# A change to a kernel

A Trainium2 kernel in Tile. Each change is traced through the code before it is run; then its result is given, and at the end why.

## The inputs

From the reference program:

~~~python
D_MODEL = 1024
BATCH = 1
SEQ = 1024
DEPTH = 2
N_MEM = 256
N_EVEN = (DEPTH + 1) // 2
N_ODD = DEPTH // 2
MIX_WIDTH = D_MODEL
EPS = 1e-6
MLA_HEADS = 8
MLA_NOPE = 64
MLA_ROPE = 32
MLA_V = 64
MLA_Q_RANK = 256
MLA_KV_RANK = 128
ROPE_THETA = 10000.0
Q_BLOCK = 128
GLA_HEADS = 4
GLA_DK = 64
GLA_DV = 128
GLA_GATE_RANK = 16
GLA_TAU = 16.0
GLA_CHUNK = 64
MLSTM_HEADS = 4
MLSTM_DH = MIX_WIDTH // MLSTM_HEADS
MLSTM_CONV = 4
MLSTM_CHUNK = 64
XATTN_HEADS = 4
XATTN_DH = D_MODEL // XATTN_HEADS
D_FF = 4 * D_MODEL
EVEN_SPLITS = (MLA_Q_RANK, MLA_KV_RANK, MLA_ROPE, GLA_HEADS * GLA_DK, GLA_HEADS * GLA_DK,
               GLA_HEADS * GLA_DV, GLA_GATE_RANK, GLA_HEADS * GLA_DV)
EVEN_IN = sum(EVEN_SPLITS)
EVEN_OUT = MLA_HEADS * MLA_V + GLA_HEADS * GLA_DV
kernel_name = "hybrid_mla_gla_mlstm_sandwich_trunk"
~~~

The reference program's inputs, by name, type and shape:

~~~text
x: float32 [1, 1024, 1024]
mem: float32 [1, 256, 1024]
positions: int32 [1, 1024]
g_mix_pre: float32 [2, 1024]
g_mix_post: float32 [2, 1024]
g_xattn_pre: float32 [2, 1024]
g_xattn_post: float32 [2, 1024]
g_mem: float32 [2, 1024]
g_ffn_pre: float32 [2, 1024]
g_ffn_post: float32 [2, 1024]
ev_w_in: float32 [1, 1024, 1968]
ev_g_q: float32 [1, 256]
ev_w_uq: float32 [1, 256, 768]
ev_g_kv: float32 [1, 128]
ev_w_ukv: float32 [1, 128, 1024]
ev_w_gate: float32 [1, 16, 256]
ev_b_gate: float32 [1, 256]
ev_g_gla: float32 [1, 128]
ev_w_out: float32 [1, 1024, 1024]
od_w_in: float32 [1, 1024, 2048]
od_conv_w: float32 [1, 4, 1024]
od_conv_b: float32 [1, 1024]
od_w_q: float32 [1, 4, 256, 256]
od_w_k: float32 [1, 4, 256, 256]
od_w_v: float32 [1, 4, 256, 256]
od_w_gates: float32 [1, 3072, 8]
od_b_gates: float32 [1, 8]
od_g_hnorm: float32 [1, 1024]
od_skip: float32 [1, 1024]
od_w_out: float32 [1, 1024, 1024]
xa_w_q: float32 [2, 1024, 1024]
xa_w_k: float32 [2, 1024, 1024]
xa_w_v: float32 [2, 1024, 1024]
xa_w_o: float32 [2, 1024, 1024]
ffn_w1: float32 [2, 1024, 4096]
ffn_w2: float32 [2, 4096, 1024]
~~~

## The kernel

This version passes the check below. Parts that the changes do not touch are left out, as marked.

~~~python
import math
from contextlib import ExitStack, contextmanager
import concourse.bass as bass
import concourse.tile as tile
from concourse import mybir
F32 = mybir.dt.float32
F32R = mybir.dt.float32r
I32 = mybir.dt.int32
U8 = mybir.dt.uint8
AF = mybir.ActivationFunctionType
ALU = mybir.AluOpType
AX = mybir.AxisListType
P = 128
D = 1024
S = 1024
NT = S // P
HALF = 512
EPS = 1e-6
NEG = -1.0e30
LEVELS = (64, 32, 16, 8, 4, 2, 1)
STAGES = ("mem", "mix0", "xa0", "ffn0", "mix1", "xa1", "ffn1")
UNITS = 45
RAW = 3
SIDE = (1, 3, 5, 7, 9, 11, 13)
def half_cols(half):
    return slice(half * HALF, half * HALF + HALF)
def tok_cols(i):
    return slice((i % 4) * P, (i % 4) * P + P)
class Stream:
    def __init__(self, k, srcs, ahead, lo_eng="dve"):
        self.k, self.srcs, self.ahead, self.lo_eng = k, list(srcs), ahead, lo_eng
        self.got, self.n = [], 0
    def fill(self, upto):
        while len(self.got) < min(upto, len(self.srcs)):
            self.got.append(self.k.fetch(self.srcs[len(self.got)], self.lo_eng))
    def next(self):
        self.fill(self.n + 1 + self.ahead)
        r = self.got[self.n]
        self.got[self.n] = None
        self.n += 1
        return r
class Trunk:
    def __init__(self, tc, T, out, stages=STAGES):
        self.tc, self.nc, self.T, self.out = tc, tc.nc, T, out
        self.stages = stages
    def u(self, shape, dt=F32, name="u"):
        return self.up.tile(shape, dt, tag="u", name=name)
    def sm(self, shape, dt=F32, name="s", bufs=2):
        return self.sp.tile(shape, dt, tag=name, name=name, bufs=bufs)
    def t2(self):
        return self.sm([P, 512], name="t2", bufs=3)
    def p1(self, name="p1"):
        return self.pp1.tile([P, 512], F32, tag="p1", name=name)
    def p2(self, name="p2"):
        return self.pp2.tile([P, 2, 512], F32, tag="p2", name=name)
    def parts(self, shape, name):
        return self.u(shape, F32R, name + "h"), self.u(shape, F32R, name + "l")
    @contextmanager
    def psum(self, n1, n2):
        PS = bass.MemoryType.PSUM
        with ExitStack() as es:
            if n1:
                self.pp1 = es.enter_context(self.tc.tile_pool(name=f"ps1_{self.npool}", bufs=n1, space=PS, reuse_waits="tile"))
            if n2:
                self.pp2 = es.enter_context(self.tc.tile_pool(name=f"ps2_{self.npool}", bufs=n2, space=PS, reuse_waits="tile"))
            self.npool += 1
            yield
    def const(self, name):
        src = self.T[name]
        t = self.cp.tile(list(src.shape), F32, name="c_" + name)
        self.nc.sync.dma_start(t, src)
        return t
    def dram(self, name, shape):
        return self.dp.tile(shape, F32, tag=name, name=name)
    def split(self, hi, lo, src, hi_eng="act", lo_eng="dve"):
        nc = self.nc
        if hi_eng == "act":
            nc.scalar.activation(hi, src, AF.Copy)
        elif hi_eng == "dve":
            nc.vector.tensor_copy(hi, src)
        else:
            nc.gpsimd.tensor_copy(hi, src)
        e = nc.vector if lo_eng == "dve" else nc.gpsimd
        e.tensor_tensor(lo, src, hi.bitcast(F32), ALU.subtract)
    def acc3(self, out, terms):
        n = len(terms)
        for i, ((lh, ll), (rh, rl)) in enumerate(terms):
            self.nc.tensor.matmul(out, lh, rh, start=i == 0, stop=False)
            self.nc.tensor.matmul(out, lh, rl, start=False, stop=False)
            self.nc.tensor.matmul(out, ll, rh, start=False, stop=i == n - 1)
    def fetch(self, src, lo_eng="dve"):
        raw = self.rp.tile([P, 1024], F32, tag="raw", name="raw")
        self.nc.sync.dma_start(raw, src)
        hi, lo = self.parts([P, 1024], "w")
        self.split(hi, lo, raw, "act", lo_eng)
        return hi, lo
    def stream_of(self, sub):
        T, l = self.T, int(sub[-1])
        if sub[:2] == "xa":
            return Stream(self, [T["xa_w_q"][l, j] for j in range(8)], 1)
        if sub[:3] == "ffn":
            return Stream(self, [T["ffn_w1" if k == "u" else "ffn_w2"][l, j] for k, j in self.ffn_order()], 3)
        if l == 0:
            return Stream(self, [T["w_in0"][j] for j in (4, 5, 6, 7, 0)] + [T["w_gvr"][j] for j in range(8)] + [T["w_in0"][j] for j in (1, 2, 3)], 3)
        return Stream(self, [T["w_in1"][j] for j in range(16)], 2)
    def prefetch(self, n):
        if self.after is not None:
            self.W = self.stream_of(self.after)
            self.W.fill(n)
    def take(self, sub):
        W = self.W or self.stream_of(sub)
        self.W = None
        return W
    def rstd(self, dst, src):
        self.nc.gpsimd.tensor_scalar(dst, src, EPS, None, ALU.add)
        self.nc.gpsimd.tensor_tensor(dst, dst, self.mhalf[:dst.shape[0], :dst.shape[-1]], ALU.pow)
    def bcast_row(self, row):
        return row.broadcast_to([P, row.shape[-1]])
    def load_gain(self, row):
        g = self.u([P, D], F32, "gain")
        self.nc.sync.dma_start(g, self.bcast_row(row))
        return g
    def hn_tiles(self, half):
        if self.hn[half] is None:
            self.hn[half] = [self.parts([P, 2, HALF], "hn") for _ in range(4)]
    def hn_rhs(self, k, half):
        h, l = self.hn[half][k // 2]
        return h[:, k % 2, :], l[:, k % 2, :]
    def hn_lhs(self, k, i):
        h, l = self.hn[i // 4][k // 2]
        return h[:, k % 2, tok_cols(i)], l[:, k % 2, tok_cols(i)]
    def transpose_hn(self, hn, i):
        nc = self.nc
        self.hn_tiles(i // 4)
        for g in range(2):
            ps = self.p1("tp")
            for q in range(4):
                k = 4 * g + q
                nc.tensor.transpose(ps[:, q * P:(q + 1) * P], hn[:, k * P:(k + 1) * P], self.ident)
            v = ps.rearrange("p (a c) -> p a c", c=P)
            for q in range(2):
                h, l = self.hn[i // 4][2 * g + q]
                self.split(h[:, :, tok_cols(i)], l[:, :, tok_cols(i)], v[:, 2 * q:2 * q + 2, :])
    def norm_pre(self, h, gpre, hn=None):
        nc = self.nc
        st = self.sm([P, 2], name="st", bufs=6)
        hn = self.u([P, D], F32, "hn") if hn is None else hn
        nc.scalar.activation(hn, h, AF.Square, scale=1.0 / 32, accum_out=st[:, 0:1])
        self.rstd(st[:, 1:2], st[:, 0:1])
        nc.vector.scalar_tensor_tensor(hn, h, st[:, 1:2], gpre, ALU.mult, ALU.mult)
        return hn
    def open_tail(self):
        self.hn = [None, None]
        return [None if g is None else self.load_gain(g) for g in self.g_rows]
    def tail(self, i, y, gpost, gpre):
        nc = self.nc
        st = self.sm([P, 2], name="st", bufs=6)
# ... lines 158 to 169 left out
    def flush(self, keep=0):
        while len(self.late) > keep:
            self.late.pop(0)()
    def side(self, n=1):
        for _ in range(n):
            if self.memory is not None and next(self.memory, None) is None:
                self.memory = None
    def out_proj(self, ops, ws):
        ps = self.p2("op")
# ... lines 179 to 190 left out
    def feature_major(self, w, half, name):
        ps = self.p1(name)
        self.acc3(ps, [(tuple(x[:, k * P:(k + 1) * P] for x in w), self.hn_rhs(k, half)) for k in range(8)])
        return ps
    def logsig(self, dst, src, bias, tmp):
        nc = self.nc
        nc.scalar.activation(tmp, src, AF.Abs, bias=bias)
        nc.scalar.activation(tmp, tmp, AF.Exp, scale=-1.0)
        nc.scalar.activation(tmp, tmp, AF.Ln, bias=1.0)
        nc.vector.tensor_scalar(dst, src, bias, 0.0, ALU.add, ALU.min)
        nc.gpsimd.tensor_tensor(dst, dst, tmp, ALU.subtract)
    def silu(self, dst, src, tmp):
        nc = self.nc
        nc.vector.tensor_scalar(tmp, src, -80.0, None, ALU.max)
        nc.scalar.activation(tmp, tmp, AF.Exp, scale=-1.0)
        nc.scalar.activation(tmp, tmp, AF.Ln, bias=1.0)
        nc.scalar.activation(tmp, tmp, AF.Exp, scale=-1.0)
        nc.vector.tensor_tensor(dst, src, tmp, ALU.mult)
    def run(self):
        tc = self.tc
        self.npool, self.W, self.late = 0, None, []
        with tc.tile_pool(name="const", bufs=1) as self.cp, \
             tc.tile_pool(name="small", bufs=2) as self.sp, \
             tc.tile_pool(name="units", bufs=UNITS) as self.up, \
             tc.tile_pool(name="raw", bufs=RAW) as self.rp, \
             tc.tile_pool(name="dram", bufs=1, space=bass.MemoryType.DRAM) as self.dp:
            self.body()
    def body(self):
        nc, T = self.nc, self.T
        st = self.stages
        subs = [s for s in st if s != "mem"]
        hs = [T["x"]] + [self.dram(f"h{j}", [S, D]) for j in range(len(subs) - 1)] + [self.out]
        names = {"mix": ("g_mix_pre", "g_mix_post"), "xa": ("g_xattn_pre", "g_xattn_post"), "ffn": ("g_ffn_pre", "g_ffn_post")}
        def gain(sub, post):
            return T[names[sub[:-1]][post]][int(sub[-1]):int(sub[-1]) + 1, :]
        self.ident = self.const("ident")
        self.mhalf = self.cp.tile([P, 8], F32, name="mhalf")
        nc.gpsimd.memset(self.mhalf, -0.5)
        self.eps = self.cp.tile([P, 1], F32, name="eps")
        nc.gpsimd.memset(self.eps, EPS)
        self.hn = [None, None]
        self.after = subs[0]
        if "mix0" not in st:
            nc.scalar.preload_act_table_set("natural_log_exp_and_others")
        with self.psum(4, 2):
            gpre = []
            def norm_x(i):
                if not gpre:
                    gpre.append(self.load_gain(gain(subs[0], 0)))
                h = self.u([P, D], F32, "h")
                nc.sync.dma_start(h, T["x"][i * P:(i + 1) * P, :])
                self.transpose_hn(self.norm_pre(h, gpre[0]), i)
            for i in range(NT):
                if i < 4:
                    norm_x(i)
                else:
                    self.late.append(lambda i=i: norm_x(i))
            self.prefetch(3)
            self.memory = self.mem_kv() if "mem" in st else None
        for n, sub in enumerate(subs):
            self.after = None if sub == subs[-1] else subs[n + 1]
            self.g_rows = (gain(sub, 1), None if self.after is None else gain(self.after, 0))
            self.src, self.dst = hs[n], hs[n + 1]
            l = int(sub[-1])
            if sub == "mix0":
                self.mix0()
            elif sub == "mix1":
                self.mix1()
            elif sub[:2] == "xa":
                self.xattn(l)
            else:
                self.ffn(l)
    @staticmethod
    def ffn_order():
        order = [("u", 0), ("u", 1)]
        for j in range(2, 32, 2):
            order += [("u", j), ("u", j + 1), ("d", j - 2), ("d", j - 1)]
        return order[:-1] + [("d", 29), ("d", 30), ("d", 31)]
    def ffn(self, l):
        nc = self.nc
        with self.psum(4, 2):
            W = self.take(f"ffn{l}")
# ... lines 273 to 287 left out
            def down(js, tails=None):
                ws = [W.next() for _ in js]
                hs = [hid.pop(j) for j in js]
                for i in range(NT):
                    c = slice(i * P, (i + 1) * P)
                    y = self.out_proj(lambda k: (hs[k][0][:, c], hs[k][1][:, c]), ws)
                    self.flush(2)
                    if not acc or len(acc) <= i:
                        acc.append(self.u([P, D], F32, "acc"))
                        nc.vector.tensor_copy(acc[i], y)
                    else:
                        nc.vector.tensor_tensor(acc[i], acc[i], y, ALU.add)
                    if tails:
                        if i == NT - 1:
                            del ws[:], hs[:]
                        if i == 0:
                            self.prefetch(3)
                        self.tail(i, acc[i], *tails)
                        acc[i] = None
            up([0, 1])
            for j in range(2, 32, 2):
                up([j, j + 1])
                down([j - 2, j - 1] if j < 30 else [28])
            down([29, 30, 31], self.open_tail())
    def mem_kv(self):
        nc, T = self.nc, self.T
        layers = sorted({int(s[-1]) for s in self.stages if s[:2] == "xa"})
        self.kv = {}
        for l in layers:
            kv = self.dram(f"kv{l}", [4, P, 1024])
            g = self.load_gain(T["g_mem"][l:l + 1, :])
            W = Stream(self, [T["xa_w_k"][l, j] for j in range(8)] + [T["xa_w_v"][l, j] for j in range(8)], 2, "pool")
            mt = [self.parts([P, 4, 256], "mt") for _ in range(2)]
            for m in range(2):
                t = self.u([P, D], F32, "mem")
                nc.sync.dma_start(t, T["mem"][m * P:(m + 1) * P, :])
                n = self.norm_pre(t, g)
                del t
                for gq in range(2):
                    ps = self.p1("tp")
                    for q in range(4):
                        k = 4 * gq + q
                        nc.tensor.transpose(ps[:, q * P:(q + 1) * P], n[:, k * P:(k + 1) * P], self.ident)
                    c = slice(m * P, m * P + P)
                    self.split(mt[gq][0][:, :, c], mt[gq][1][:, :, c], ps.rearrange("p (a c) -> p a c", c=P))
            del n
            yield True
            def mem(k, c=slice(None)):
                return tuple(x[:, k % 4, c] for x in mt[k // 4])
            for head in range(4):
                kt = self.u([P, 512], F32, "kt")
                ps = self.p1("kp").rearrange("p (a b) -> p a b", b=256)
                for e in range(2):
                    w = W.next()
                    self.acc3(ps[:, e, :], [(tuple(x[:, k * P:(k + 1) * P] for x in w), mem(k)) for k in range(8)])
                nc.scalar.activation(kt, ps.rearrange("p a b -> p (a b)"), AF.Copy)
                nc.sync.dma_start(kv[head, :, :512], kt)
                yield True
            for head in range(4):
                kt = self.u([P, 512], F32, "kt")
                ps = self.p1("vp").rearrange("p (a b) -> p a b", b=256)
                w = [W.next() for _ in range(2)]
                for m in range(2):
                    self.acc3(ps[:, m, :], [(mem(k, slice(m * P, m * P + P)), tuple(x[:, k % 4 * 256:k % 4 * 256 + 256] for x in w[k // 4])) for k in range(8)])
                del w
                nc.scalar.activation(kt, ps.rearrange("p a b -> p (a b)"), AF.Copy)
                nc.sync.dma_start(kv[head, :, 512:], kt)
                if head == 3:
                    self.kv[l] = kv
                yield True
    def xattn(self, l):
        nc, T = self.nc, self.T
        sc = 1.0 / 16
        W = self.take(f"xa{l}")
        ws, q, oT, pend = [], {}, {}, {}
        def proj(head, half):
            qh, ql = self.parts([P, 2, HALF], "q")
            for e in range(2):
                j = 2 * head + e
                if len(ws) <= j:
                    ws.append(W.next())
                ps = self.feature_major(ws[j], half, "q")
                self.split(qh[:, e, :], ql[:, e, :], ps)
                if half == 1:
                    ws[j] = None
            q[head, half] = (qh, ql)
        def scores(head, half):
            qh, ql = q.pop((head, half))
            kv = self.fetch(self.kv[l][head])
            st = self.sm([P, 16], name="stx", bufs=4)
            pt = self.u([P, 4, 256], F32, "prob")
            for ii in range(2):
                ps = self.p1("sc").rearrange("p (a b) -> p a b", b=256)
                for a in range(2):
                    c = slice((2 * ii + a) * P, (2 * ii + a + 1) * P)
                    self.acc3(ps[:, a, :], [((qh[:, e, c], ql[:, e, c]), tuple(x[:, e * 256:e * 256 + 256] for x in kv)) for e in range(2)])
                w = slice(2 * ii, 2 * ii + 2)
                nc.vector.tensor_reduce(st[:, w], ps, AX.X, ALU.max, negate=True)
                nc.gpsimd.tensor_scalar(st[:, 4 + 2 * ii:6 + 2 * ii], st[:, w], sc, None, ALU.mult)
                for a in range(2):
                    i = 2 * ii + a
                    nc.scalar.activation(pt[:, i, :], ps[:, a, :], AF.Exp, bias=st[:, 4 + i:5 + i], scale=sc, accum_out=st[:, 8 + i:9 + i])
                nc.vector.reciprocal(st[:, 12 + 2 * ii:14 + 2 * ii], st[:, 8 + 2 * ii:10 + 2 * ii])
                for a in range(2):
                    i = 2 * ii + a
                    nc.gpsimd.tensor_scalar(pt[:, i, :], pt[:, i, :], st[:, 12 + i:13 + i], None, ALU.mult)
            pend[head, half] = (pt, kv)
        def values(head, half):
            pt, kv = pend.pop((head, half))
            ph, pl = self.parts([P, 2, HALF], "pt")
            for m in range(2):
                ps = self.p1("pT")
                for i in range(4):
                    nc.tensor.transpose(ps[:, i * P:(i + 1) * P], pt[:, i, m * P:(m + 1) * P], self.ident)
                self.split(ph[:, m, :], pl[:, m, :], ps)
            oh, ol = self.parts([P, 2, HALF], "o")
            for e in range(2):
                ps = self.p1("pv")
                self.acc3(ps, [(tuple(t[:, 512 + m * 256 + e * P:][:, :P] for t in kv), (ph[:, m, :], pl[:, m, :])) for m in range(2)])
                self.split(oh[:, e, :], ol[:, e, :], ps)
            oT[head, half] = (oh, ol)
        def out(i):
            c = tok_cols(i)
            y = self.out_proj(lambda k: tuple(t[:, k % 2, c] for t in oT[k // 2, i // 4]), wo)
            if i == NT - 1:
                del wo[:]
                oT.clear()
                self.prefetch(3)
            if i > 3:
                self.flush(max(1, 6 - i))
            self.tail(i, y, *tails)
# ... lines 419 to 439 left out
    def rope_tables(self):
        nc, T = self.nc, self.T
# ... lines 442 to 473 left out
        self.tc.add_manual_dep(pre.ins, last.ins.name, mybir.DependencyInfo(mybir.DependencyClass.NoSync, mybir.DependencyReason.DATA), reason="table set")
    def mix0(self):
        nc, T = self.nc, self.T
# ... lines 477 to 481 left out
        lmask = self.cp.tile([P, len(LEVELS), P], U8, name="lmask")
# ... lines 483 to 486 left out
        ggla = self.cp.tile([P, P], F32, name="ggla")
        nc.sync.dma_start(ggla, self.bcast_row(T["g_gla"]))
        ones = self.cp.tile([P, P], F32, name="ones")
        nc.gpsimd.memset(ones, 1.0)
        W = self.take("mix0")
# ... lines 492 to 494 left out
        def four(x):
            return bass.AP(x.tensor, x.offset, [list(x.ap[0]), [0, 2], [0, 2], [1, P]])
        def heads(x):
            return x.rearrange("p r (a b) -> p r a b", b=P)
        with self.psum(4, 2):
            QK = [self.u([P, 2, 2, 256], F32, "qk") for _ in range(4)]
# ... lines 501 to 535 left out
        def tok(i, ws, ps):
            for k in range(8):
                lh, ll = self.hn_lhs(k, i)
                wh, wl = ws[k // 2]
                c = half_cols(k % 2)
                mm(ps, lh, wh[:, c], start=k == 0, stop=False)
                mm(ps, lh, wl[:, c], start=False, stop=False)
                mm(ps, ll, wh[:, c], start=False, stop=k == 7)
        def sel(t, c, off, aps):
            a = t[:, c % 2, :, :]
            return bass.AP(a.tensor, a.offset + off, [list(a.ap[0])] + aps)
        def gram(lhs, rhs):
            g = self.p2("gr")
            for hd in range(4):
                b, p = hd % 2, hd // 2
                r, w = slice(64 * b, 64 * b + 64), slice(p * P, p * P + P)
                mm(g[:, b, w], lhs[r, w], rhs[r, w], start=True, stop=True)
            return heads(g[:, :, 0:256])
        with self.psum(2, 3):
# ... lines 555 to 558 left out
            def gate(c):
                ps = self.p1("r")
                tok(c, wr, ps)
                srg = front[c][:, 0, :]
                self.silu(srg, ps, self.t2())
                s4 = srg.rearrange("p (a b) -> p a b", b=P)
                nc.gpsimd.tensor_tensor(s4, s4, ggla.unsqueeze(1).broadcast_to([P, 4, P]), ALU.mult)
            def intra(c):
                front[c] = self.u([P, 2, 512], F32, "gbuf")
                at = front[c][:, 1, :].rearrange("p (r x) -> p r x", r=2)
                qk, b = QK[c // 2], Bu[c // 2]
                kc, qc = qk[:, c % 2, 0, :], qk[:, c % 2, 1, :]
                nc.vector.tensor_tensor(heads(at), gram(kc, qc), four(self.ident), ALU.mult)
                lev = [self.u([P, 4, 256], F32, "lev") for _ in range(2)]
                for li, h in enumerate(LEVELS):
                    nb = 256 // (2 * h)
                    pat = [[2 * h, nb], [256 + h, 2], [1, h]]
                    e = lev[li // 4][:, li % 4, :]
                    ev = e.rearrange("p (n t h) -> p n t h", t=2, h=h)
                    nc.gpsimd.tensor_tensor(ev, sel(b, c, 0, pat), sel(b, c, h - 1, [[2 * h, nb], [256, 2], [0, h]]), ALU.subtract)
                    nc.scalar.activation(e, e, AF.Exp, scale=1.0 / 16)
                    nc.vector.tensor_tensor(ev, ev, sel(qk, c, 0, pat), ALU.mult)
                    nc.vector.copy_predicated(heads(at), four(lmask[:, li, :]), gram(e, e))
            def inter(c):
# ... lines 583 to 598 left out
                if c < NT - 1:
# ... lines 600 to 608 left out
                    for hd in range(4):
                        r0, p = 64 * (hd % 2), hd // 2
                        mm(sp[r0:r0 + 64, p * P:(p + 1) * P], kt[:, hd * 64:hd * 64 + 64], v[:, hd * P:(hd + 1) * P], start=True, stop=True)
                    for p in range(2):
                        w = slice(p * P, p * P + P)
                        if c:
                            nc.vector.scalar_tensor_tensor(St[c % 2][:, p, :], St[(c - 1) % 2][:, p, :], eb[:, p * P + 127:p * P + 128], sp[:, w], ALU.mult, ALU.add)
                        else:
                            nc.vector.tensor_copy(St[0][:, p, :], sp[:, w])
                sq, stt = self.t2(), self.sm([P, 8], name="stg")
                nc.scalar.activation(sq.rearrange("p (r x) -> p r x", r=2), o[:, :, 0:256], AF.Square, scale=128.0 ** -0.5)
                nc.vector.tensor_reduce(stt[:, 0:4], sq.rearrange("p (a b) -> p a b", b=P), AX.X, ALU.add)
                self.rstd(stt[:, 4:8], stt[:, 0:4])
                for hd in range(4):
# ... lines 623 to 631 left out
            def latent_in(j):
                w = W.next()
                t = self.u([P, S], F32, "lat")
                for half in range(2):
                    ps = self.feature_major(w, half, "in")
                    nc.scalar.activation(t[:, half_cols(half)], ps, AF.Copy)
                nc.sync.dma_start(lat[j], t)
            def latent(src, gain, n):
                part = []
                for j in src:
                    part.append(self.u([P, S], F32, "lat"))
                    nc.sync.dma_start(part[-1], lat[j])
                res = [self.parts([P, S], "lat") for _ in part]
                for half in range(2):
# ... lines 646 to 652 left out
                    nc.scalar.activation(rs, ps, AF.Ln, bias=self.eps)
                    nc.scalar.activation(rs, rs, AF.Exp, scale=-0.5)
                    for a, x in enumerate(part):
                        nc.vector.scalar_tensor_tensor(x[:, c], x[:, c], gain[:, a:a + 1], rs, ALU.mult, ALU.mult)
                        self.split(res[a][0][:, c], res[a][1][:, c], x[:, c])
                return res
            def rope():
                t = [self.u([P, S], F32, "rope") for _ in range(2)]
                for a in range(2):
                    nc.sync.dma_start(t[a], self.rope[a])
                return t
            def rope_keys():
                pe, kr = self.u([P, S], F32, "pe"), self.u([P, S], F32, "kr")
                nc.sync.dma_start(pe, lat[0])
                cs, sn = rope()
                nc.vector.tensor_tensor(pe[0:32, :], pe[0:32, :], cs[0:32, :], ALU.mult)
                nc.vector.tensor_tensor(pe[32:64, :], pe[32:64, :], sn[32:64, :], ALU.mult)
                nc.scalar.activation(kr[0:32, :], pe[32:64, :], AF.Copy)
                nc.vector.tensor_tensor(kr[64:96, :], pe[0:32, :], kr[0:32, :], ALU.add)
                for b in range(2):
                    self.split(kk[b][0][64:96, :], kk[b][1][64:96, :], kr[64:96, :], lo_eng="pool")
            intra(0)
            gv = [self.u([P, 2, 512], F32, "gv") for _ in range(4)]
            for i in range(NT):
                ps = self.p1("gv")
                tok(i, wv, ps)
                nc.scalar.activation(gv[i // 2][:, i % 2, :], ps, AF.Copy)
            del wv
            wr = [W.next() for _ in range(4)]
            for c in range(NT):
                if c < NT - 1:
                    intra(c + 1)
                gate(c)
                if c < 3:
                    latent_in(c + 1)
                elif c < 5:
                    self.side(2)
                elif c == 5:
                    kn = latent((3,), gkv, 128)[0]
                elif c == 6:
                    qn = latent((1, 2), gq, 256)
                else:
                    kk = [self.parts([96, S], "k") for _ in range(2)]
                    rope_keys()
                inter(c)
            del wr, QK, Bu, gS, St, gv
        self.hn = [None, None]
        with self.psum(4, 2):
# ... lines 701 to 709 left out
            def uq(grp, t, half):
                ps = self.p1("uq")
                self.acc3(ps, [(tuple(w[:, t * 256 + k * P:t * 256 + k * P + P] for w in wuq[grp]), tuple(x[:, half_cols(half)] for x in qn[k])) for k in range(2)])
                return ps
            def group(grp):
# ... lines 715 to 717 left out
                for half in range(2):
# ... lines 719 to 721 left out
                    nc.vector.tensor_tensor(x[:, c], uq(grp, 0, half), cs[:, c], ALU.mult)
                    nc.gpsimd.tensor_tensor(x[:, c], x[:, c], t2, ALU.add)
                qpe[grp] = self.parts([P, S], "qpe")
                self.split(*qpe[grp], x, lo_eng="pool")
                V[grp] = [self.parts([P, 4, 256], "V") for _ in range(2)]
                for i in range(NT):
                    ps = self.p1("V")
                    t = slice(i * P, (i + 1) * P)
# ... lines 730 to 746 left out
            def pair_k(pair):
                for half in range(2):
                    c = half_cols(half)
                    ps = self.p1("uk")
                    w = slice(pair * P, pair * P + P)
                    self.acc3(ps, [(tuple(x[:, w] for x in wkv), tuple(x[:, c] for x in kn))])
                    for b in range(2):
                        self.split(kk[b][0][0:64, c], kk[b][1][0:64, c], ps[64 * b:64 * b + 64, :])
            def scores(pair, b, r):
                N = 256 * (r + 1)
# ... lines 757 to 761 left out
                for a in range(2):
                    i = 2 * r + a
                    if r > 1:
                        pt = self.u([P, 1024], F32, "prob")
                    elif not a:
                        pt = self.u([P, 2, 512], F32, "prob")
                    t = slice(i * P, (i + 1) * P)
                    ps = self.p2("sc")
                    v = ps[:, 0:nch, 0:w]
                    for n in range(nch):
                        kc = slice(n * w, n * w + w)
                        last = n == nch - 1
                        mm(ps[:, n, 0:w], qh[:, t], kh[:, kc], start=True, stop=False)
                        mm(ps[:, n, 0:w], qh[:, t], kl[:, kc], start=False, stop=False)
                        mm(ps[:, n, 0:w], ql[:, t], kh[:, kc], start=False, stop=not last)
                        if last:
                            mm(ps[:, n, w - 256:w], unit, cmask[:, a, :], start=False, stop=True)
                    st = self.sm([P, 4], name="sta", bufs=6)
                    nc.vector.tensor_reduce(st[:, 0:1], v, AX.XY, ALU.max, negate=True)
                    nc.gpsimd.tensor_scalar(st[:, 1:2], st[:, 0:1], asc, None, ALU.mult)
                    p = pt[:, 0:N] if r > 1 else pt[:, a, 0:N]
                    nc.scalar.activation(p.rearrange("p (a b) -> p a b", a=nch), v, AF.Exp, bias=st[:, 1:2], scale=asc, accum_out=st[:, 2:3])
                    nc.vector.reciprocal(st[:, 3:4], st[:, 2:3])
                    nc.vector.tensor_scalar(p, p, st[:, 3:4], None, ALU.mult)
                    pts.append(p)
                probs[pair, b, r] = pts
            def turn(pair, b, r):
                pts = probs.pop((pair, b, r))
                probs[pair, b, r] = xs = []
                for jp in range(r + 1):
                    tp = self.p1("pT").rearrange("p (j a q) -> p j a q", j=2, a=2)
                    for jj in range(2):
                        for a in range(2):
                            nc.tensor.transpose(tp[:, jj, a, :], pts[a][:, (2 * jp + jj) * P:(2 * jp + jj + 1) * P], self.ident)
                    x = self.u([P, 2, 2, 256], F32R, "pTs")
                    self.split(x[:, 0], x[:, 1], tp.rearrange("p j a q -> p j (a q)"))
                    xs.append(x)
            def values(pair, b, r):
                xs = probs.pop((pair, b, r))
                vc = slice((2 * pair + b) % 4 * 64, (2 * pair + b) % 4 * 64 + 64)
                for half in range(2):
                    if (pair // 2, half) not in aT:
                        aT[pair // 2, half] = self.parts([P, 2, HALF], "aT")
                po = self.p1("pv")
                for j in range(2 * r + 2):
                    x, jj = xs[j // 2], j % 2
                    vh, vl = (t[:, j % 4, vc] for t in V[pair // 2][j // 4])
                    mm(po[0:64, :256], vh, x[:, 0, jj, :], start=j == 0, stop=False)
                    mm(po[0:64, :256], vh, x[:, 1, jj, :], start=False, stop=False)
                    mm(po[0:64, :256], vl, x[:, 0, jj, :], start=False, stop=j == 2 * r + 1)
                ah, al = aT[pair // 2, r // 2]
                w = slice((r % 2) * 256, (r % 2) * 256 + 256)
                self.split(ah[64 * b:64 * b + 64, pair % 2, w], al[64 * b:64 * b + 64, pair % 2, w], po[0:64, :256])
            seq = [(pair, b, r) for pair in range(4) for b in range(2) for r in range(4)]
            for n, (pair, b, r) in enumerate(seq):
                if n % 16 == 0:
                    group(pair // 2)
                if n % 8 == 0:
                    pair_q(pair)
                    pair_k(pair)
                scores(*seq[n])
                if n % 16 in SIDE:
                    self.side()
                if n > 1:
                    values(*seq[n - 2])
                if n:
                    turn(*seq[n - 1])
            values(*seq[-2])
            turn(*seq[-1])
            values(*seq[-1])
            del kk, kn, qn, wkv, cm, cmr, cmask, unit
            for d in (wuq, qpe, V, qs, probs):
                d.clear()
        with self.psum(4, 2):
            wo = [self.fetch(T["w_out0"][k]) for k in range(8)]
            tails = self.open_tail()
            for i in range(NT):
                c = tok_cols(i)
                g, gh = self.u([P, 4, P], F32, "g"), self.u([P, 2, 4, P], F32R, "gT")
                nc.sync.dma_start(g.rearrange("p a b -> p (a b)"), gd[i])
                self.split(gh[:, 0], gh[:, 1], g)
                def ops(k):
                    if k >= 4:
                        return gh[:, 0, k - 4, :], gh[:, 1, k - 4, :]
                    t = aT[k // 2, i // 4]
                    return t[0][:, k % 2, c], t[1][:, k % 2, c]
                y = self.out_proj(ops, wo)
                self.flush(1)
                if i == NT - 1:
                    del wo[:]
                    aT.clear()
                    self.prefetch(3)
                self.tail(i, y, *tails)
    def mix1(self):
        nc, T = self.nc, self.T
        mm = nc.tensor.matmul
        cw, cb = self.const("conv_w"), self.const("conv_b")
        gh, skip = self.const("g_hnorm"), self.const("skip")
        bgt = self.const("b_gates")
        tmask = self.const("tmask")
        W = self.take("mix1")
        qd, kd, xd, zd = (self.dram(n, [NT, P, 8, P]) for n in ("qd", "kd", "xd", "zd"))
        vd = self.dram("vd", [NT, P, 4, 256])
        def put(dst, half, head, t):
            for e in range(2):
                nc.sync.dma_start(dst[4 * half:4 * half + 4, :, 2 * head + e, :].rearrange("c p t -> p c t"),
                                  t[:, e, :].rearrange("p (c t) -> p c t", t=P))
        with self.psum(6, 1):
# ... lines 870 to 873 left out
            def weights(head):
                wv, wT = self.u([P, 1024], F32, "wvraw"), self.u([P, 2, 512], F32, "wqkT")
                nc.sync.dma_start(wv, T["w_v"][head])
                nc.sync.dma_start(wT.rearrange("p a b -> p (a b)"), T["w_qkT"][head])
                wqk = self.fetch(T["w_qk"][head])
                x = self.u([P, 2, 512], F32R, "wvs")
                wvs = (x[:, 0], x[:, 1])
                self.split(wvs[0], wvs[1], wv[:, :512])
                fold = self.u([36, 2, 256], F32, "fold")
                for a in range(2):
                    ps = self.p1("fold")
                    srcs = [(2, wv[:, 512:])] if a else [(0, wT[:, 0, :]), (1, wT[:, 1, :])]
                    ops = [(m, w, et) for m, w in srcs for et in range(2)]
                    for i, (m, w, et) in enumerate(ops):
                        mm(ps[:36, :256], wg[:, head * 6 + m * 2 + et, :], w[:, et * 256:et * 256 + 256], start=i == 0, stop=i == len(ops) - 1)
                    nc.scalar.activation(fold[:, a, :], ps[:36, :256], AF.Copy)
                ps = self.p1("foldT")
                for a in range(2):
                    for dt in range(2):
                        nc.tensor.transpose(ps[:, (2 * a + dt) * 36:(2 * a + dt) * 36 + 36], fold[:, a, dt * P:(dt + 1) * P], self.ident[:36, :36])
                gf = self.u([P, 2, 4, 36], F32R, "gf")
                self.split(gf[:, 0], gf[:, 1], ps[:, :144].rearrange("p (a b) -> p a b", b=36))
                return wqk, wvs, gf
            def front(head):
                w2 = [W.next() for _ in range(2)]
                xm = [self.u([P, S + 3], F32, "xm") for _ in range(2)]
                for e in range(2):
                    nc.gpsimd.memset(xm[e][:, 0:3], 0.0)
                xs, xcs = {}, {}
                for half in range(2):
                    if half:
                        self.flush()
                    h0 = half * HALF
                    xs[half] = self.parts([P, 2, HALF], "xm")
                    xc = self.u([P, 2, HALF], F32, "xc")
                    for e in range(2):
                        j = 2 * head + e
                        ps = self.feature_major(w2[e], half, "xm")
                        x = xm[e][:, 3 + h0:3 + h0 + HALF]
                        nc.scalar.activation(x, ps, AF.Copy)
                        self.split(xs[half][0][:, e, :], xs[half][1][:, e, :], x, lo_eng="pool")
                        y = xc[:, e, :]
                        nc.vector.tensor_scalar(y, xm[e][:, h0:h0 + HALF], cw[:, j, 0:1], cb[:, j:j + 1], ALU.mult, ALU.add)
                        for tap in range(1, 4):
                            nc.vector.scalar_tensor_tensor(y, xm[e][:, h0 + tap:h0 + tap + HALF], cw[:, j, tap:tap + 1], y, ALU.mult, ALU.add)
                        self.silu(y, y, self.t2())
                    xcs[half] = xc
                heads[head] = (weights(head), xs, xcs)
            def back(head):
                (wqk, wvs, gf), xs, xcs = heads.pop(head)
                for half in range(2):
                    c = half_cols(half)
                    xc = xcs[half]
                    xh, xl = self.parts([P, 2, HALF], "xc")
                    self.split(xh, xl, xc)
                    for e in range(2):
                        j = 2 * head + e
                        nc.gpsimd.tensor_scalar(xc[:, e, :], xc[:, e, :], skip[:, j:j + 1], None, ALU.mult)
                    put(xd, half, head, xc)
                    ps = self.p1("gates")
                    self.acc3(ps[:36, :], [((gf[:, 0, e, :], gf[:, 1, e, :]), (xh[:, e, :], xl[:, e, :])) for e in range(2)]
                              + [((gf[:, 0, 2 + e, :], gf[:, 1, 2 + e, :]), tuple(x[:, e, :] for x in xs[half])) for e in range(2)])
                    if head == 0:
                        nc.scalar.activation(gacc[:, c], ps[:36, :], AF.Copy)
                    else:
                        nc.vector.tensor_tensor(gacc[:, c], ps[:36, :], gacc[:, c], ALU.add)
                    for m, dst in ((0, qd), (1, kd)):
                        t = self.u([P, 2, HALF], F32, "qkt")
                        for e in range(2):
                            ps = self.p1("qk")
                            self.acc3(ps, [(tuple(w[:, m * 512 + k * 256 + e * P:m * 512 + k * 256 + e * P + P] for w in wqk), (xh[:, k, :], xl[:, k, :])) for k in range(2)])
                            nc.scalar.activation(t[:, e, :], ps, AF.Copy, scale=1.0 if m else 1.0 / 16)
                        put(dst, half, head, t)
                    t = self.u([P, 4, 256], F32, "vt")
# ... lines 948 to 960 left out
            R = self.u([P, S], F32, "R")
            nc.gpsimd.memset(R, 0.0)
            reset = self.u([4, S], F32, "reset")
            nc.sync.dma_start(reset, T["reset1"])
            row = [self.u([4, S], F32, f"row{i}") for i in range(5)]
            ig, lf, m, b, tmp = row
            def chunks(t):
                return t.rearrange("p (c t) -> p c t", t=P)
            nc.scalar.activation(tmp, gacc[32:36, :], AF.Abs, bias=bgt[32:36, :])
            nc.scalar.activation(tmp, tmp, AF.Exp, scale=-1.0)
            nc.scalar.activation(tmp, tmp, AF.Ln, bias=1.0)
            nc.vector.tensor_scalar(lf, gacc[32:36, :], bgt[32:36, :], 0.0, ALU.add, ALU.min)
            nc.vector.tensor_scalar(ig, gacc[0:4, :], bgt[0:4, :], None, ALU.add)
            nc.vector.tensor_tensor(lf, lf, tmp, ALU.subtract)
            nc.vector.tensor_tensor_scan(m, lf, ig, 0.0, ALU.add, ALU.max)
            nc.vector.tensor_tensor_scan(b, reset, lf, 0.0, ALU.mult, ALU.add)
            x, y = lf, ig
            nc.vector.tensor_tensor(x, b, m, ALU.subtract)
            nc.vector.tensor_tensor(y, ig, b, ALU.subtract)
            mp, xe = self.sm([4, 8], name="mp", bufs=1), self.sm([4, 8], name="xe", bufs=1)
            nc.gpsimd.memset(mp, 0.0)
            nc.vector.tensor_copy(mp[:, 1:8], chunks(m)[:, 0:7, P - 1])
            nc.vector.tensor_copy(xe, chunks(x)[:, :, P - 1])
            nc.vector.tensor_copy(R[0:4, :], y)
            nc.scalar.activation(R[32:36, :], m, AF.Exp, scale=-1.0)
            nc.vector.tensor_tensor(chunks(tmp), chunks(y), xe.unsqueeze(2).broadcast_to([4, 8, P]), ALU.add)
            nc.scalar.activation(R[64:68, :], tmp, AF.Exp)
            nc.vector.tensor_tensor(chunks(b), chunks(x), mp.unsqueeze(2).broadcast_to([4, 8, P]), ALU.add)
            nc.scalar.activation(b, b, AF.Exp)
            xu = self.dram("xu", [NT, 2, 4, P])
            nc.sync.dma_start(xu[:, 0].rearrange("c h t -> h c t"), chunks(x))
            nc.sync.dma_start(xu[:, 1].rearrange("c h t -> h c t"), chunks(b))
            del row, ig, lf, m, b, tmp, x, y, gacc, reset
            for head in range(4):
                w2 = [W.next() for _ in range(2)]
                for half in range(2):
                    sz = self.u([P, 2, HALF], F32, "sz")
                    for e in range(2):
                        ps = self.feature_major(w2[e], half, "z")
                        self.silu(sz[:, e, :], ps, self.t2())
                    put(zd, half, head, sz)
            del w2, sz
        self.hn = [None, None]
        mT = {}
        with self.psum(8, 0):
            C = [self.u([P, 2, 257], F32, "C") for _ in range(4)]
            ch = {}
            def within(c):
                qc, kc = self.u([P, 8, P], F32, "qc"), self.u([P, 8, P], F32, "kc")
                va = self.u([P, 4, 257], F32, "va")
                bx = self.u([P, 2, 4, P], F32, "bx")
                nc.sync.dma_start(kc.rearrange("p a b -> p (a b)"), kd[c].rearrange("p a b -> p (a b)"))
                nc.sync.dma_start(qc.rearrange("p a b -> p (a b)"), qd[c].rearrange("p a b -> p (a b)"))
                nc.sync.dma_start(bx.rearrange("p a h t -> p (a h t)"), self.bcast_row(xu[c:c + 1].rearrange("c a h t -> c (a h t)")))
                nc.sync.dma_start(va[:, :, 0:256], vd[c])
                nc.gpsimd.memset(va[:, :, 256:257], 1.0)
                ps = self.p1("Rt")
                nc.tensor.transpose(ps[:, 0:P], R[:, c * P:(c + 1) * P], self.ident)
                cl = self.sm([P, 3, 4], name="cl", bufs=3)
                nc.scalar.activation(cl, ps[:, 0:96].rearrange("p (a b) -> p a b", b=32)[:, :, 0:4], AF.Copy)
                ew = self.u([P, 4, P], F32, "ew")
                for h in range(4):
                    nc.vector.scalar_tensor_tensor(ew[:, h, :], bx[:, 0, h, :], cl[:, 0, h:h + 1], tmask, ALU.add, ALU.add)
                nc.scalar.activation(ew, ew, AF.Exp)
                ps = self.p1("S").rearrange("p (a b) -> p a b", b=P)
                for h in range(4):
                    for e in range(2):
                        mm(ps[:, h, :], kc[:, 2 * h + e, :], qc[:, 2 * h + e, :], start=e == 0, stop=e == 1)
                nc.vector.tensor_tensor(ew, ew, ps, ALU.mult)
                if c:
                    q4 = qc.rearrange("p (h e) t -> p h e t", e=2)
                    nc.gpsimd.tensor_tensor(q4, q4, bx[:, 1].unsqueeze(2).broadcast_to([P, 4, 2, P]), ALU.mult)
                kw = None
                if c < NT - 1:
                    kw = self.u([P, 4, 256], F32, "kw")
                    for hh in range(2):
                        ps = self.p1("kT")
                        for a in range(4):
                            nc.tensor.transpose(ps[:, a * P:(a + 1) * P], kc[:, 4 * hh + a, :], self.ident)
                        for a in range(2):
                            h = 2 * hh + a
                            nc.scalar.activation(kw[:, h, :], ps[:, a * 256:a * 256 + 256], AF.Copy, scale=cl[:, 2, h:h + 1])
                ch[c] = (qc, va, bx, cl, ew, kw)
            def across(c):
                qc, va, bx, cl, ew, kw = ch.pop(c)
                xg, zg = self.u([P, 8, P], F32, "xg"), self.u([P, 8, P], F32, "zg")
                for t, src in ((xg, xd), (zg, zd)):
                    nc.sync.dma_start(t.rearrange("p a b -> p (a b)"), src[c].rearrange("p a b -> p (a b)"))
                st = self.sm([P, 4, 8], name="stm1")
                bn = self.sm([P, 4, 6], name="bn")
                hb = self.u([P, D], F32, "hb")
                for h in range(4):
                    ps = self.p1("num")
                    mm(ps[:, 0:257], ew[:, h, :], va[:, h, :], start=True, stop=c == 0)
                    if c:
                        for e in range(2):
                            mm(ps[:, 0:257], qc[:, 2 * h + e, :], C[h][:, e, :], start=False, stop=e == 1)
                    nc.vector.bn_stats(bn[:, h, :], ps[:, 0:256])
                    nc.vector.bn_aggr(st[:, h, 0:2], bn[:, h, :])
                    w = st[:, h, 2:3]
                    s = st[:, h, 3:4]
                    nc.vector.tensor_reduce(w, ps[:, 256:257], AX.X, ALU.max, apply_absolute_value=True)
                    nc.vector.tensor_tensor(w, w, cl[:, 1, h:h + 1], ALU.max)
                    nc.vector.reciprocal(w, w)
                    nc.vector.tensor_tensor(s, st[:, h, 1:2], w, ALU.mult)
                    nc.vector.tensor_scalar(s, s, w, EPS, ALU.mult, ALU.add)
                    nc.gpsimd.tensor_tensor(s, s, self.mhalf[:, 0:1], ALU.pow)
                    nc.vector.tensor_tensor(s, s, w, ALU.mult)
                    nc.vector.tensor_scalar(hb[:, h * 256:h * 256 + 256], ps[:, 0:256], st[:, h, 0:1], s, ALU.subtract, ALU.mult)
                if c < NT - 1:
                    for h in range(4):
                        for e in range(2):
                            ps = self.p1("C")
                            mm(ps[:, 0:257], kw[:, h, e * P:e * P + P], va[:, h, :], start=True, stop=True)
                            if c:
                                nc.vector.scalar_tensor_tensor(C[h][:, e, :], C[h][:, e, :], bx[:, 1, h, P - 1:P], ps[:, 0:257], ALU.mult, ALU.add)
# ... lines 1077 to 1106 left out
def pack(inputs):
    import numpy as np
    f = {k: np.asarray(v) for k, v in inputs.items()}
    def fm(w):
        K, N = w.shape
        return np.ascontiguousarray(w.reshape(K // P, P, N // P, P).transpose(2, 1, 0, 3).reshape(N // P, P, K))
    def km(w):
        return np.ascontiguousarray(w.reshape(w.shape[0] // P, P, w.shape[1]))
    def cols(v):
        return np.ascontiguousarray(v.reshape(-1, P).T)
    A = {}
# ... lines 1118 to 1130 left out
    def swap(t):
        return np.concatenate([t[..., 16:], t[..., :16]], axis=-1)
# ... lines 1133 to 1141 left out
        grp.append(np.concatenate([a.reshape(2, P, P).transpose(1, 0, 2).reshape(P, 256) for a in t], axis=1))
# ... lines 1143 to 1152 left out
    A["inv_freq"] = np.tile(inv, 8)[:, None]
    A["rope_sign"] = np.tile(np.repeat(np.float32([-1, 1]), 16), 4)[:, None]
# ... lines 1155 to 1164 left out
    def blk(w):
        return w.reshape(2, P, 256).transpose(1, 0, 2).reshape(P, 512)
# ... lines 1167 to 1181 left out
    A["reset1"] = np.tile(rs[:4], (1, 8))
# ... lines 1183 to 1186 left out
def kernel(**inputs):
# ... lines 1188 to 1190 left out
    A = pack(inputs)
    nc = bacc.Bacc("TRN2", target_bir_lowering=False, num_devices=1)
    arrays = {f"in_{k}_dram": v for k, v in A.items()}
    T = {k: nc.dram_tensor(f"in_{k}_dram", v.shape, mybir.dt.from_np(v.dtype), kind="ExternalInput").ap() for k, v in A.items()}
    out = nc.dram_tensor("out_0_dram", (S, D), F32, kind="ExternalOutput").ap()
# ... lines 1196 to 1200 left out
~~~

## The check

Each version is built for the chip and then run in the instruction-level simulator with its race detector on. The run must end, and the outputs must be finite and agree with the reference within bounds. A version can fail by a data race, a semaphore race, a deadlock, NaN or inf, wrong values, a read of memory that it has not written, or a refusal by the build. The simulator fills memory that was never written with NaN and refuses most reads of bytes that still belong to an earlier tile. Tile gives a tile its slot at its first write; tiles of one tag take their slots in the order in which the code first writes them, while other ready work may be reordered; a deadlock over slots is found when the kernel is built. The race detector takes semaphore waits and drains, with what follows from them, as order. Queue order serves between TensorE's matmuls and transposes, except in the row-tile case below; on another engine it does not order a compute instruction's write after an earlier compute instruction's read, whatever the distance. It also counts as data races, when nothing orders them, two engines on one PSUM bank and 32-partition quadrant, reads included; two matmuls from different row tiles of one tiling mode into one bank and quadrant; and two Pool instructions in which different Q7 cores both read or both write the same 16 partitions, the cores being counted from each operand's start partition. A wait on an engine's compute instruction covers its earlier compute instructions. Most reads of SBUF or PSUM bytes last written under another tensor's name are refused, padding included.

## Change 1, to the kernel above

~~~diff
--- before.py
+++ after.py
@@ -19,9 +19,10 @@
 NEG = -1.0e30
 LEVELS = (64, 32, 16, 8, 4, 2, 1)
 STAGES = ("mem", "mix0", "xa0", "ffn0", "mix1", "xa1", "ffn1")
-UNITS = 45
+UNITS = 46
 RAW = 3
-SIDE = (1, 3, 5, 7, 9, 11, 13)
+VT = 3
+SIDE = (1, 3, 4, 5, 7, 9, 11, 13)
 def half_cols(half):
     return slice(half * HALF, half * HALF + HALF)
 def tok_cols(i):
@@ -233,20 +234,22 @@
         if "mix0" not in st:
             nc.scalar.preload_act_table_set("natural_log_exp_and_others")
         with self.psum(4, 2):
-            gpre = []
+            gpre = self.load_gain(gain(subs[0], 0))
+            hs0 = [self.u([P, D], F32, "h") for _ in range(NT)]
+            for i in range(4):
+                nc.sync.dma_start(hs0[i], T["x"][i * P:(i + 1) * P, :])
             def norm_x(i):
-                if not gpre:
-                    gpre.append(self.load_gain(gain(subs[0], 0)))
-                h = self.u([P, D], F32, "h")
-                nc.sync.dma_start(h, T["x"][i * P:(i + 1) * P, :])
-                self.transpose_hn(self.norm_pre(h, gpre[0]), i)
+                if i < 4:
+                    nc.sync.dma_start(hs0[i + 4], T["x"][(i + 4) * P:(i + 5) * P, :])
+                self.transpose_hn(self.norm_pre(hs0[i], gpre), i)
+                hs0[i] = None
             for i in range(NT):
                 if i < 4:
                     norm_x(i)
                 else:
                     self.late.append(lambda i=i: norm_x(i))
             self.prefetch(3)
-            self.memory = self.mem_kv() if "mem" in st else None
+            self.kv, self.memory = {}, self.mem_kv() if "mem" in st else None
         for n, sub in enumerate(subs):
             self.after = None if sub == subs[-1] else subs[n + 1]
             self.g_rows = (gain(sub, 1), None if self.after is None else gain(self.after, 0))
@@ -312,7 +315,6 @@
     def mem_kv(self):
         nc, T = self.nc, self.T
         layers = sorted({int(s[-1]) for s in self.stages if s[:2] == "xa"})
-        self.kv = {}
         for l in layers:
             kv = self.dram(f"kv{l}", [4, P, 1024])
             g = self.load_gain(T["g_mem"][l:l + 1, :])
@@ -323,6 +325,7 @@
                 nc.sync.dma_start(t, T["mem"][m * P:(m + 1) * P, :])
                 n = self.norm_pre(t, g)
                 del t
+                yield True
                 for gq in range(2):
                     ps = self.p1("tp")
                     for q in range(4):
@@ -671,9 +674,10 @@
                 nc.vector.tensor_tensor(kr[64:96, :], pe[0:32, :], kr[0:32, :], ALU.add)
                 for b in range(2):
                     self.split(kk[b][0][64:96, :], kk[b][1][64:96, :], kr[64:96, :], lo_eng="pool")
-            intra(0)
             gv = [self.u([P, 2, 512], F32, "gv") for _ in range(4)]
             for i in range(NT):
+                if i == VT:
+                    intra(0)
                 ps = self.p1("gv")
                 tok(i, wv, ps)
                 nc.scalar.activation(gv[i // 2][:, i % 2, :], ps, AF.Copy)
@@ -896,9 +900,7 @@
                 return wqk, wvs, gf
             def front(head):
                 w2 = [W.next() for _ in range(2)]
-                xm = [self.u([P, S + 3], F32, "xm") for _ in range(2)]
-                for e in range(2):
-                    nc.gpsimd.memset(xm[e][:, 0:3], 0.0)
+                xm = [self.u([P, S], F32, "xm") for _ in range(2)]
                 xs, xcs = {}, {}
                 for half in range(2):
                     if half:
@@ -909,13 +911,14 @@
                     for e in range(2):
                         j = 2 * head + e
                         ps = self.feature_major(w2[e], half, "xm")
-                        x = xm[e][:, 3 + h0:3 + h0 + HALF]
+                        x = xm[e][:, h0:h0 + HALF]
                         nc.scalar.activation(x, ps, AF.Copy)
                         self.split(xs[half][0][:, e, :], xs[half][1][:, e, :], x, lo_eng="pool")
                         y = xc[:, e, :]
-                        nc.vector.tensor_scalar(y, xm[e][:, h0:h0 + HALF], cw[:, j, 0:1], cb[:, j:j + 1], ALU.mult, ALU.add)
-                        for tap in range(1, 4):
-                            nc.vector.scalar_tensor_tensor(y, xm[e][:, h0 + tap:h0 + tap + HALF], cw[:, j, tap:tap + 1], y, ALU.mult, ALU.add)
+                        nc.vector.tensor_scalar(y, x, cw[:, j, 3:4], cb[:, j:j + 1], ALU.mult, ALU.add)
+                        for d in range(1, 4):
+                            lo = 0 if half else d
+                            nc.vector.scalar_tensor_tensor(y[:, lo:], xm[e][:, h0 + lo - d:h0 + HALF - d], cw[:, j, 3 - d:4 - d], y[:, lo:], ALU.mult, ALU.add)
                         self.silu(y, y, self.t2())
                     xcs[half] = xc
                 heads[head] = (weights(head), xs, xcs)
@@ -1007,7 +1010,7 @@
             ch = {}
             def within(c):
                 qc, kc = self.u([P, 8, P], F32, "qc"), self.u([P, 8, P], F32, "kc")
-                va = self.u([P, 4, 257], F32, "va")
+                va = self.rp.tile([P, 4, 257], F32, tag="raw", name="va")
                 bx = self.u([P, 2, 4, P], F32, "bx")
                 nc.sync.dma_start(kc.rearrange("p a b -> p (a b)"), kd[c].rearrange("p a b -> p (a b)"))
                 nc.sync.dma_start(qc.rearrange("p a b -> p (a b)"), qd[c].rearrange("p a b -> p (a b)"))
~~~

### Trace

1. The diff, hunk by hunk.
 - `UNITS` 45 to 46; new `VT = 3`; `SIDE` gains 4.
 - `body`: `gpre` becomes one tile; `hs0` holds eight `h` tiles, the first four loaded up front and `i + 4` loaded in `norm_x(i)`. `self.kv = {}` moves from `mem_kv` to here.
 - `mem_kv`: one more `yield True` inside `for m`.
 - `mix0`: `intra(0)` moves to trip 3 of the `gv` loop.
 - `front`: `xm` loses its three pad columns and its memset; the taps are rewritten.
 - `within`: `va` moves from tag `u` to tag `raw`.

2. SBUF size. The largest printed `u` tile was `[P, S + 3]` or `va`: 4108 and 4112 bytes, both 4128 after padding to 32. Now the largest printed is 1024 fp32 = 4096.
 - Units: 45 × 4128 = 185760 before, 46 × 4096 = 188416 now.
 - Raw: 3 × 4096 = 12288 before, 3 × 4128 = 12384 now.
 - Net growth is 2752 bytes.
 - Small pool: `t2` 6144, `st` 192, `stx` 256, `sta` 192, `stg` 64, `stm1` 256, `bn` 192, `cl` 192, `mp` and `xe` 64: 7552.
 - Printed constants: ident 512, mhalf and eps 64, lmask 896, ggla 512, ones 512, conv_w 128, four small ones 128, tmask 512: 3264.
 - Sum: 200800 + 7552 + 3264 = 211616. The Trainium skill's SBUF page gives 224 KiB less 16 KiB of descriptor scratch, about 208 KiB, which leaves about 1,200. Constants in left-out lines of `mix0` come on top, so the total cannot be formed. What is printed fits; this stays a residual risk.

3. `norm_x`. Are the bytes of `hs0[i]` written before use? Tiles 0 to 3 are written by the loop above. `norm_x(0)` writes 4, and `norm_x(3)` writes 7 from rows `(3+4)*P:(3+5)*P` = 896:1024. The late calls 4 to 7 skip the `if i < 4` branch and read `hs0[4..7]`. `hs0[i] = None` comes after the last use. `norm_pre` uses `gpre` as a tile, and no `gpre[0]` remains.

4. Slots here. First writes go gain, h0 to h3, h4, hn scratch, the `hn` halves. After trip 3 the live ones are gain 1, h4 to h7 4, half 0 of `hn` 4 × 2 = 8: 13. `prefetch(3)` adds 6, making 19. The early part of `mix0` is partly left out. A generous count is five weights held plus three ahead 16, half 0 8, `QK` 4, `Bu` 4, gain 1, h 4, making 37. `norm_x(4)` then adds scratch 1 and half 1 of `hn` 8, reaching 46 if h4 were still held. But h4 has no reader after `norm_pre`, so its slot comes back without waiting for anything later. No cycle is visible.

5. `intra(0)` at `i == 3`. Does it read anything not ready? It reads `QK[0]`, `Bu[0]`, `ident`, `lmask`, all earlier than its former place. It writes `front[0]`, `lev`, and p2 tiles through `gram`; `tok` uses p1. Pools are `psum(2, 3)`, 2 + 6 = 8 banks, two tags, and the p1 tile of trip 2 is finished before the call. `gram` puts row groups b = 0 and b = 1 into `g[:, b, w]`, different banks. The first reader, `inter(0)`, and the `gate(0)` write of `front[0][:, 0, :]` both come after the loop.
 Units at that point: hn 16, `wv` 8, ahead 6, `QK` 4, `Bu` 4 (if one each), gv 2, front 1, lev 2 = 43. The later gv tiles take the places of `lev`. At `intra(1)` the old load, then front and lev, is unaltered and now has one slot more.

6. `mem_kv` yields. Per layer: 2 new + 1 + 4 + 4 = 11, so 22; before, 18. Printed calls: `side(2)` at c = 3 and 4 gives 4, and `SIDE` now has 8 entries over 32 trips, 16, so 20 (18 before). `self.kv[0]` is set before yield 11, well inside. `self.kv[1]` is set just before yield 22. Is layer 1 then missing at `self.fetch(self.kv[l][head])` in xa1? The printed calls leave two heads undone at the end of `mix0`. Further calls may stand in left-out lines of `xattn`, `ffn` and `mix0`. A run whose stages hold "mem" and "xa0" but not "mix0" is provided for (`if "mix0" not in st`), and nothing printed would then drive the generator, so a driver in unseen lines is plausible. Initialising `self.kv` in `body` is harmless for such a driver. This cannot be closed; it is not a shown failure.

7. State across the new yield. `n` and `g` are alive across it; `t` is deleted. On resumption `ps` is fresh and `mt` columns `c` for m = 0, then m = 1, are all written before `mem(k)` is read. Units held here are `g`, `n` and at most four `mt`, fewer than the key phase, which holds `mt` 4 plus weights ahead 4. Trip 4 of `SIDE` adds one p1 user between `scores` and `values`; its PSUM tile is drained by its own split or copy.

8. Convolution. Old tap k at output t read padded column t + k, that is x[t + k − 3] with weight k. New: weight 3 with x[t], then `3 - d` with x[t − d].
 - Half 0, d = 1: `y[:, 1:]` 511 wide, source 0:511.
 - Half 0, d = 3: `y[:, 3:]` 509 wide, source 0:509, weight column 0:1. The omitted columns would have had zero added.
 - Half 1, d = 2: source 510:1022, 512 wide, crossing into columns that ScalarE wrote for half 0.
 - Every source column is written by `nc.scalar.activation(x, ps, AF.Copy)`, and none lies past 1024. Output and in1 are the same range, and both SBUF inputs start at partition 0. fp32 offsets of 4 bytes meet element alignment. The removed memset had only the pad as readers. Only the order of additions differs.

9. `va` in raw. Shape `[P, 4, 257]`, 4112 bytes, fits the enlarged slot. DMA writes `0:256` and Pool memsets `256:257` of each head, so all 1028 elements carry the name `va` before the matmuls read 257 per head. These two disjoint fp32 writes in SBUF need no order between them. For reuse, Tile orders both writers after the previous tile's release.

10. Slots of raw. `va(c)` lives from `within(c)` to the matmuls of `across(c)`. The driving loop is left out. With one chunk of lookahead two are live, and a `fetch` has the third, released by its own split. Earlier fetch tiles are released by ScalarE and VectorE work that does not depend on `va`. `va(3)` needs `va(0)`, released by `across(0)`, which such a loop writes earlier. No cycle shows.

11. Weighing. No printed line shows a fault. The riskiest new access is `va` in the three-slot raw pool, closed by `ch.pop(c)` in `across` and by its two writes covering all 1028 columns. Open points are the generator count of step 6 and the narrow space margin of step 2, both resting on unseen lines. The forecast is a pass.

Verdict before the run: it passes the check (chance of passing: 80 in 100).

### Result

The version deadlocked.

~~~text
DeadlockException: Deadlock detected!
Tile wh_6877 (needed by I-6879, InstActivation from kernel.py::79) is waiting for a slot of tag 'u' of pool 'units' (bufs=46); all of that tag's slots are held by hn_6554, hn_6659, hnh_6171, hnh_6173, hnh_6175, hnh_6177, hnh_6527, hnh_6529, hnh_6531, hnh_6533, hnl_6172, hnl_6174, hnl_6176, hnl_6178, hnl_6528, hnl_6530, hnl_6532, hnl_6534, mth_4005, mth_4007, mtl_4006, mtl_4008, qh_6681, qh_6737, qh_6805, ql_6682, ql_6738, ql_6806, wh_5620, wh_5626, wh_6642, wh_6648, wh_6654, wh_6741, wh_6774, wh_6809, wh_6842, wl_5621, wl_5627, wl_6643, wl_6649, wl_6655, wl_6742, wl_6775, wl_6810, wl_6843.
Tile raw_7215 (needed by I-7216, InstDMACopy from kernel.py::94) is waiting for a slot of tag 'raw' (without tag= or offset=, a tile's tag is its name) of pool 'raw' (bufs=3); all of that tag's slots are held by raw_6875, raw_6971, raw_7075.
If the tiles on a line above must be live at the same time, raise bufs= for their tag or give some of them another tag.
  line 1199, in kernel: with tile.TileContext(nc) as tc:
~~~

## Trying a fix

All 46 slots of tag 'u' are held when `wh_6877` needs one. The holders are 16 `hn` halves, 2 `hn` scratch tiles, 6 `q` tiles, 14 tiles of seven `xa0` weights, four `mt` and the pairs from `wh_5620` and `wh_5626`. The last eight belong to an unfinished `mem_kv`: step 6 counted 22 yields against 20 printed calls, but not the slots. After layer 1's second value head, 12 weights are used and 14 fetched: two pairs held, four `mt` unread. Before the change, 18 calls met 18 yields. The added `yield True` costs four calls; `SIDE` gained only two. The `raw` line follows, since `raw_6875` feeds the blocked split. The repair must supply two calls inside `mix0`. Entry 6 of `SIDE` gives them, where `scores` has r = 2 and the fewest probability tiles are live.

~~~diff
--- before.py
+++ after.py
@@ -23,5 +23,5 @@
 RAW = 3
 VT = 3
-SIDE = (1, 3, 4, 5, 7, 9, 11, 13)
+SIDE = (1, 3, 4, 5, 6, 7, 9, 11, 13)
 def half_cols(half):
     return slice(half * HALF, half * HALF + HALF)
~~~

Nine entries over two groups give 18 calls, with `side(2)` twice 22, so both layers finish at n = 29 and eight units come free before `xa0`. Layer 1's value heads fall at n = 23, 25, 27 and 29, as before the change, and n = 6 and 22 carry fewer probability tiles than the neighbouring calls. The remaining risk is `va` in the three-slot `raw` pool, whose driving loop is left out; a pass is likelier. Chance of passing: 82 in 100.

The patched version passed the check.

The run confirms that two more generator calls end the stall, and the narrow space and `va` in `raw` pass too; the version was not run on a chip. The patch cures the fault and gives up no part of the change. "four `mt` unread" is false: key heads and two value heads have read them, and two heads still must. "must supply two calls" is too strong: one yield fewer per layer would match 20 calls.

## Why change 1 failed

The rule is that a slot comes back only after its tile's last use, while first writes of one tag keep the order of the code. It rests on the check's words and the message's slot list. A suspended generator thus keeps units for readers written later than the `xattn` proj that wants one, and no weight in `ws` comes back before its reads at `half == 1`. The earlier kernel was protected because its calls in `mix0` reached the generator's last yield.

On a chip. The build stops while the instructions are being ordered, so no program exists and nothing reaches a chip.

The trace in hindsight. Step 6 counted 22 yields against 20 calls correctly, then asked only whether `self.kv[1]` would exist, and ended "not a shown failure". It never asked what the suspended generator holds. Its guess of a later driver was sound: the error came when the TileContext closed, after tracing, so `self.kv[l]` had been found for xa1.

Step 7 had the missing number, "`mt` 4 plus weights ahead 4", but used it only as a bound on what the new yield holds. No step counted units in `xattn`, where weights of the first half stand beside `hn` and `q`. The call order there is left out, yet eight extra units against one extra slot was a printed warning.

Step 11 named `va` in raw as the riskiest access; it was not the cause, and the patched version passes with it. Its forecast of a pass was false, since it left the generator count of step 6 open without adding up its units. The space margin of step 2 did not bite either.

To carry over. When a change alters the yields or the calls of a generator that is driven a fixed number of times, recount calls against yields. If the calls fall short, add the tiles that its remaining work still reads to the slot count of the phase that follows.
